# A change to a kernel

A Trainium2 kernel in Tile. Each change is traced through the code before it is run; then its result is given, and at the end why.

## The inputs

From the reference program:

~~~python
D_MODEL = 1024
BATCH = 1
SEQ = 512
DEPTH = 2
N_A_LAYERS = DEPTH // 2
N_B_LAYERS = DEPTH - N_A_LAYERS
D_SSM = D_MODEL
SSM_GROUP = 16
N_GROUPS = D_SSM // SSM_GROUP
STATE = 64
N_HEADS = 16
HEAD_DIM = 64
D_ATT = N_HEADS * HEAD_DIM
D_FF = 2816
CONV_W = 3
Q_BLOCK = 128
EPS = 1e-6
DT_MIN = 1e-3
DT_MAX = 1e-1
kernel_name = "yoco_s5_stickbreaking_convffn"
_drawn_inputs = setup_inputs
def setup_inputs(seed: int = 0) -> dict:
    key = jax.random.key(seed)
    ks = jax.random.split(key, 24)
    f32 = jnp.float32
    nrm = lambda k, shape, s: jax.random.normal(k, shape, f32) * s
    n_idx = jnp.arange(STATE, dtype=f32)
    return {
        "x": jax.random.normal(ks[0], (BATCH, SEQ, D_MODEL), f32),
        "norm_mix": 1.0 + nrm(ks[1], (DEPTH, D_MODEL), 0.02),
        "norm_ffn": 1.0 + nrm(ks[2], (DEPTH, D_MODEL), 0.02),
        "norm_kv": 1.0 + nrm(ks[3], (D_MODEL,), 0.02),
        "norm_final": 1.0 + nrm(ks[4], (D_MODEL,), 0.02),
        "ssm_w_in": nrm(ks[5], (N_A_LAYERS, D_MODEL, D_SSM), D_MODEL ** -0.5),
        "ssm_a_re": -0.5 * jnp.exp(nrm(ks[6], (N_A_LAYERS, N_GROUPS, STATE), 0.05)),
        "ssm_a_im": math.pi * n_idx + nrm(ks[7], (N_A_LAYERS, N_GROUPS, STATE), 0.01),
        "ssm_log_dt": jax.random.uniform(ks[8], (N_A_LAYERS, N_GROUPS), f32,
                                         minval=math.log(DT_MIN), maxval=math.log(DT_MAX)),
        "ssm_b_re": nrm(ks[9], (N_A_LAYERS, N_GROUPS, STATE, SSM_GROUP), (2 * SSM_GROUP) ** -0.5),
        "ssm_b_im": nrm(ks[10], (N_A_LAYERS, N_GROUPS, STATE, SSM_GROUP), (2 * SSM_GROUP) ** -0.5),
        "ssm_c_re": nrm(ks[11], (N_A_LAYERS, N_GROUPS, SSM_GROUP, STATE), (2 * STATE) ** -0.5),
        "ssm_c_im": nrm(ks[12], (N_A_LAYERS, N_GROUPS, SSM_GROUP, STATE), (2 * STATE) ** -0.5),
        "ssm_d": nrm(ks[13], (N_A_LAYERS, N_GROUPS, SSM_GROUP), 1.0),
        "ssm_w_glu": nrm(ks[14], (N_A_LAYERS, D_SSM, 2 * D_MODEL), D_SSM ** -0.5),
        "kv_w": nrm(ks[15], (D_MODEL, 2 * D_ATT), D_MODEL ** -0.5),
        "attn_w_q": nrm(ks[16], (N_B_LAYERS, D_MODEL, D_ATT), D_MODEL ** -0.5),
        "attn_w_o": nrm(ks[17], (N_B_LAYERS, D_ATT, D_MODEL), D_ATT ** -0.5),
        "ffn_w_up": nrm(ks[18], (DEPTH, D_MODEL, 2 * D_FF), D_MODEL ** -0.5),
        "ffn_conv_w": nrm(ks[19], (DEPTH, CONV_W, 1, D_FF), CONV_W ** -0.5),
        "ffn_conv_b": nrm(ks[20], (DEPTH, D_FF), 0.01),
        "ffn_w_down": nrm(ks[21], (DEPTH, D_FF, D_MODEL), D_FF ** -0.5),
    }
def setup_inputs(seed=0):
    import zlib
    import numpy as np
    out = dict(_drawn_inputs(seed))
    spreads = {}
    factors = {'norm_mix': 5.397,
     'norm_ffn': 2.792,
     'norm_kv': 5.365,
     'norm_final': 2.871,
     'ssm_a_re': 8.0,
     'ssm_b_re': 3.203,
     'ssm_b_im': 3.168,
     'ssm_c_re': 3.215,
     'ssm_c_im': 3.161,
     'ffn_conv_b': 8.0}
    for name, (base, spread) in spreads.items():
        noise = np.random.default_rng([zlib.crc32(name.encode()), seed]).standard_normal(out[name].shape)
        drawn = base * np.exp(spread * noise) if base else spread * noise
        out[name] = __import__('jax').numpy.asarray(drawn.astype(out[name].dtype))
    for name, factor in factors.items():
        out[name] = (out[name] * factor).astype(out[name].dtype)
    return out
~~~

## The kernel

This version passes the check below. Parts that the changes do not touch are left out, as marked.

~~~python
from contextlib import ExitStack
import concourse.bass as bass
import concourse.tile as tile
from concourse import mybir
from concourse._compat import with_exitstack
F32 = mybir.dt.float32
F32R = mybir.dt.float32r
I32 = mybir.dt.int32
AF = mybir.ActivationFunctionType
ALU = mybir.AluOpType
MUL, ADD, SUB, MAX, MIN = ALU.mult, ALU.add, ALU.subtract, ALU.max, ALU.min
PSUM = bass.MemoryType.PSUM
DRAM = bass.MemoryType.DRAM
P = 128
S = 512
KT = 8
NH = 16
FT = 22
FF_CHUNKS = ((0, 8), (8, 15), (15, 22))
EPS = 1e-6
AW = 22
MAGIC = 12582912.0
NMIX0, NFFN0, NKV, NMIX1, NFFN1, NFIN = range(6)
def bc(ap, axis, shape):
    return ap.unsqueeze(axis).to_broadcast(shape)
@with_exitstack
def trunk(ctx: ExitStack, tc: tile.TileContext, A, out):
    nc = tc.nc
    V, SC, PE, GP = nc.vector, nc.scalar, nc.tensor, nc.gpsimd
    const = ctx.enter_context(tc.tile_pool(name="const", bufs=1))
    wp = ctx.enter_context(tc.tile_pool(name="wp", bufs=3))
    tp = ctx.enter_context(tc.tile_pool(name="tp", bufs=42))
    sm = ctx.enter_context(tc.tile_pool(name="sm", bufs=2))
    ps = ctx.enter_context(tc.tile_pool(name="ps", bufs=8, space=PSUM))
    dr = ctx.enter_context(tc.tile_pool(name="dr", bufs=3, space=DRAM))
    def T(name, dt=F32):
        return tp.tile([P, S], dt, tag="t", name=name)
    def B(name):
        return ps.tile([P, S], F32, tag="b", name=name)
    def mm(o, lhsT, rhs, start, stop):
        PE.matmul(o, lhsT=lhsT, rhs=rhs, start=start, stop=stop, skip_group_check=True)
    def stt(o, a, s, b, op0, op1, eng=None):
        (eng or V).scalar_tensor_tensor(out=o, in0=a, scalar=s, in1=b, op0=op0, op1=op1)
    def tt(o, a, b, op, eng=None):
        (eng or V).tensor_tensor(out=o, in0=a, in1=b, op=op)
    def ts(o, a, s1, s2=None, op0=MUL, op1=None):
        if s2 is None:
            V.tensor_scalar(out=o, in0=a, scalar1=s1, scalar2=None, op0=op0)
        else:
            V.tensor_scalar(out=o, in0=a, scalar1=s1, scalar2=s2, op0=op0, op1=op1)
    x = const.tile([P, KT, S], F32, name="x")
    for k in range(KT):
        nc.sync.dma_start(out=x[:, k], in_=A["xT"][:, k])
    cst = const.tile([P, 6, KT], F32, name="gn")
    nc.scalar.dma_start(out=cst, in_=A["gn"])
    ident = const.tile([P, P], F32, name="ident")
    nc.scalar.dma_start(out=ident, in_=A["ident"])
    ones = const.tile([P, P], F32, name="ones")
    GP.memset(ones, 1.0)
    def gcol(i, k):
        return cst[:, i, k:k + 1]
    def load_split(src, cols, gain=None, name="w"):
        raw = wp.tile([P, 8 * P], F32, tag="raw", name=name + "r", bufs=4)[:, :cols * P]
        nc.sync.dma_start(out=raw, in_=src)
        if gain is not None:
            r3 = raw.rearrange("p (k n) -> p k n", n=P)
            tt(r3, r3, bc(cst[:, gain, :], 2, [P, KT, P]), MUL)
        hi = wp.tile([P, 8 * P], F32R, tag="hi", name=name + "h")[:, :cols * P]
        lo = wp.tile([P, 8 * P], F32R, tag="lo", name=name + "l")[:, :cols * P]
        SC.copy(out=hi, in_=raw)
        tt(lo, raw, hi, SUB)
        return hi, lo
    def gemm(bank, w, xs, first=True, last=True):
        hi, lo = w
        n = len(xs)
        for k, (xh, xl) in enumerate(xs):
            c = slice(k * P, (k + 1) * P)
            mm(bank, hi[:, c], xh, first and k == 0, False)
            mm(bank, hi[:, c], xl, False, False)
            mm(bank, lo[:, c], xh, False, last and k == n - 1)
    def split_x(k, gain, perm=False):
        xk = x[:, k]
        h, l = T("xh", F32R), T("xl", F32R)
        ho, lo_ = h, l
        if perm:
            xk = xk.rearrange("p (c j) -> p j c", j=8)
            ho = h.rearrange("p (j c) -> p j c", j=8)
            lo_ = l.rearrange("p (j c) -> p j c", j=8)
        if gain is None:
            SC.copy(out=ho, in_=xk)
            tt(lo_, xk, ho, SUB)
        else:
            SC.activation(out=ho, in_=xk, func=AF.Copy, scale=gcol(gain, k))
            stt(lo_, xk, gcol(gain, k), ho, MUL, SUB)
        return h, l
    class Stat:
        def __init__(self):
            self.acc = None
        def add(self, k):
            sq = T("sq")
            SC.activation(out=sq, in_=x[:, k], func=AF.Square)
            if self.acc is None:
                self.acc = sq
            else:
                tt(self.acc, self.acc, sq, ADD)
        def finish(self):
            b = B("stat")
            for i in range(4):
                mm(b[:, i:i + 1], self.acc[:, i * P:(i + 1) * P], ones[:, 0:1], True, True)
            v = sm.tile([P, 4], F32, name="sv")
            ts(v, b[:, 0:4], 1.0 / 1024.0, EPS, MUL, ADD)
            it = sm.tile([P, 4], I32, name="si")
            ts(it, v.bitcast(I32), 1, op0=ALU.logical_shift_right)
            f = sm.tile([P, 4], F32, name="sf")
            V.tensor_copy(out=f, in_=it)
            yi = sm.tile([P, 4], I32, name="sy")
            ts(yi, f, -1.0, 1597463007.0, MUL, ADD)
            r = sm.tile([P, 4], F32, name="sr0")
            V.tensor_copy(out=r, in_=yi.bitcast(F32))
            for n in range(3):
                q = sm.tile([P, 4], F32, name="sq2")
                tt(q, r, r, MUL)
                stt(q, q, -0.5, v, MUL, MUL)
                r2 = sm.tile([P, 4], F32, name=f"sr{n + 1}")
# ... lines 125 to 127 left out
            dg3 = dg.rearrange("p (a c) -> p a c", c=P)
            tt(dg3, bc(ident, 1, [P, 4, P]), bc(r, 2, [P, 4, P]), MUL)
            b2 = B("rbp")
            mm(b2, ones, dg, True, True)
            rb = T("rb")
            SC.copy(out=rb, in_=b2)
            return rb, r
    def s5(xs, rb, st_next):
        with tc.tile_pool(name="s5", bufs=1) as sp, ExitStack() as wctx:
            def L(name, shape, bufs=None, dt=F32):
                return sp.tile([P] + shape, dt, name=name, **({"bufs": bufs} if bufs else {}))
# ... lines 139 to 143 left out
            def T16(name):
                return T(name).rearrange("p (a h) -> p a h", h=16)
            br, bi, ci = T16("br"), T16("bi"), T16("ci")
            cr = L("cr", [32, 16])
# ... lines 148 to 151 left out
            pp = pctx.enter_context(tc.tile_pool(name="s5p", bufs=1))
            def s32(dt=F32):
                cnt[0] += 1
                return pp.tile([P, 32], dt, name=f"q{cnt[0]}")
            def op2(a, b, op):
                o = s32()
                tt(o, a, b, op)
                return o
            def exp_acc(z):
                zc, k, r, p = s32(), s32(), s32(), s32()
# ... lines 162 to 173 left out
                stt(o, p, 1.0, e.bitcast(F32), ADD, MUL)
                return o
            dt = exp_acc(ldt)
            mag = exp_acc(op2(are, dt, MUL))
# ... lines 178 to 220 left out
            def cmul(xr, xi, yr, yi, o_r, o_i, tmp):
                ta, tb = tmp
                tt(ta, xr, yr, MUL)
                tt(tb, xi, yi, MUL)
                tt(o_r, ta, tb, SUB)
                tt(ta, xr, yi, MUL)
                tt(tb, xi, yr, MUL)
                tt(o_i, ta, tb, ADD)
# ... lines 229 to 276 left out
            for half in range(2):
                hp = slice(16 * half, 16 * half + 16)
                tbh = tb[:, :, hp]
                for lv in range(6):
                    n = 1 << lv
                    sh = [P, 2, 16, n]
                    q1, q2 = (wp.tile([P, 8 * P], F32, tag="raw", name="tq", bufs=4)
# ... lines 284 to 290 left out
            sp2 = wctx.enter_context(tc.tile_pool(name="s5w", bufs=2))
            def v4(t, a=4):
                return t.rearrange("p (a b) -> p a b", a=a)
            sh8 = [P, 4, 8, 16]
            def v5(t):
                return t.rearrange("p (a e h) -> p a e h", a=4, e=8)
            ys = []
            for n in range(KT):
# ... lines 299 to 305 left out
                us = dr.tile([8, 16, 8, 64], F32, tag="us", name="us")
# ... lines 307 to 324 left out
                kx = sp2.tile([P, 240], F32, name="kx")
# ... lines 326 to 328 left out
                ksc = dr.tile([8, 16, 240], F32, tag="ks", name="ks")
                nc.sync.dma_start(out=ksc.rearrange("g h k -> (g h) k"), in_=kx)
                mt8 = sp2.tile([P, 8, 128], F32, name="m8")
# ... lines 332 to 343 left out
                for b_ in (bnr, bni):
# ... lines 345 to 347 left out
                    bt = T("bts")
                    SC.copy(out=bt, in_=pb)
                    bts.append(bt)
                vb = B("v")
                vb4 = vb.rearrange("p (r q c) -> p r q c", r=2, q=4)
                for ri in range(2):
                    for q in range(4):
                        for g2 in range(2):
                            mm(vb4[64 * g2:64 * g2 + 64, ri, q],
                               v4(bts[ri])[:, q, 64 * g2:64 * g2 + 64], u83[:, g2 * 4 + q], True, True)
                tc_, ts_ = tb[:, 0, pr].rearrange("p q c -> p (q c)"), tb[:, 1, pr].rearrange("p q c -> p (q c)")
                sh2 = [P, 2, 256]
                p1, p2 = T("p1"), T("p2")
                a1, a2 = v4(p1, 2), v4(p2, 2)
                tt(a1, v4(vb, 2), bc(tc_, 1, sh2), MUL)
                tt(a2, v4(vb, 2), bc(ts_, 1, sh2), MUL)
                wv = T("wv")
                tt(wv[:, 0:256], a1[:, 0], a2[:, 1], ADD)
                tt(wv[:, 256:512], a1[:, 1], a2[:, 0], SUB)
                rv = T("rv")
                m_ = sp2.tile([P, 256], F32, name="mt")
                m4 = v4(m_)
                GP.tensor_copy(out=m4, in_=bc(mg8[:, pr], 2, [P, 4, 64]))
                GP.memset(m4[:, :, 0:1].rearrange("p q o -> p (q o)"), 0.0)
                for ri in range(2):
                    c = slice(256 * ri, 256 * ri + 256)
                    V.tensor_tensor_scan(out=rv[:, c], data0=m_, data1=wv[:, c], initial=0.0, op0=MUL, op1=ADD)
                p1, p2 = T("p1"), T("p2")
                a1, a2 = v4(p1, 2), v4(p2, 2)
                tt(a1, v4(rv, 2), bc(tc_, 1, sh2), MUL)
                tt(a2, v4(rv, 2), bc(ts_, 1, sh2), MUL)
                xv = T("xv")
                xv4 = xv.rearrange("p (r q c) -> p r q c", r=2, q=4)
                GP.memset(xv4[:, :, :, 0:1].rearrange("p r q o -> p (r q) o"), 0.0)
                r1 = p1.rearrange("p (r q c) -> p r q c", r=2, q=4)
                r2_ = p2.rearrange("p (r q c) -> p r q c", r=2, q=4)
                tt(xv4[:, 0, :, 1:64], r1[:, 0, :, 0:63], r2_[:, 1, :, 0:63], SUB)
                tt(xv4[:, 1, :, 1:64], r1[:, 1, :, 0:63], r2_[:, 0, :, 0:63], ADD)
                yb = B("y")
                yb3 = v4(yb)
                for q in range(4):
                    for g2 in range(2):
                        mm(yb3[64 * g2:64 * g2 + 64, q], u83[:, g2 * 4 + q], mt8[:, 2 * q + g2], q == 0, False)
                for q in range(4):
                    for ri, cm in ((0, cmr), (1, cmn)):
                        for g2 in range(2):
                            rows = slice(64 * g2, 64 * g2 + 64)
                            mm(yb3[rows, q], xv4[rows, ri, q], v4(cm)[rows, q], False, ri == 1)
                y8 = T("y8")
                SC.activation(out=y8.rearrange("p (j q h) -> p q j h", q=4, j=8),
                              in_=yb.rearrange("p (q j h) -> p q j h", q=4, j=8), func=AF.Gelu_apprx_tanh)
                yt = B("yt")
                yt3 = v4(yt, 8)
                for j in range(8):
                    for g2 in range(2):
                        rows = slice(64 * g2, 64 * g2 + 64)
                        mm(yt3[rows, j], y8[rows, 64 * j:64 * j + 64], ident[rows, rows], True, True)
                yh, yl = T("yh", F32R), T("yl", F32R)
                SC.copy(out=yh, in_=yt)
                tt(yl, yt, yh, SUB)
                ys.append((yh, yl))
        for n in range(KT):
            wv_ = load_split(A["w_glu"][n, 0], 8, name="wv")
            bv = B("glv")
            gemm(bv, wv_, ys)
            wg_ = load_split(A["w_glu"][n, 1], 8, name="wg")
            bg = B("glg")
            gemm(bg, wg_, ys)
            sg = T("sg")
            SC.activation(out=sg, in_=bg, func=AF.Sigmoid)
            tt(sg, bv, sg, MUL)
            xn = x[:, n].rearrange("p (c j) -> p j c", j=8)
            tt(xn, xn, sg.rearrange("p (j c) -> p j c", j=8), ADD)
            st_next(n)
    def ffn(layer, xs, rb, st_next):
        cw = const.tile([P, FT, 4], F32, name=f"cw{layer}")
        nc.scalar.dma_start(out=cw, in_=A["conv"][layer])
        for ci, (f0, f1) in enumerate(FF_CHUNKS):
            acts = []
            for f in range(f0, f1):
                wg = load_split(A["w_up"][layer, f, 0], 8, name="wg")
                bg = B("fg")
                gemm(bg, wg, xs)
                wu = load_split(A["w_up"][layer, f, 1], 8, name="wu")
                bu = B("fu")
                gemm(bu, wu, xs)
                g = T("g")
                tt(g, bg, rb, MUL)
                acc = T("acc")
                SC.activation(out=acc, in_=g, func=AF.Identity, scale=cw[:, f, 2:3], bias=cw[:, f, 3:4])
                stt(acc[:, 1:], g[:, :S - 1], cw[:, f, 1:2], acc[:, 1:], MUL, ADD)
                stt(acc[:, 2:], g[:, :S - 2], cw[:, f, 0:1], acc[:, 2:], MUL, ADD)
                s = T("s")
                SC.activation(out=s, in_=acc, func=AF.Silu)
                u = T("u")
                tt(u, bu, rb, MUL)
                tt(u, u, s, MUL)
                ah, al = T("ah", F32R), T("al", F32R)
                SC.copy(out=ah, in_=u)
                tt(al, u, ah, SUB)
                acts.append((ah, al))
            for n in range(KT):
                w = load_split(A["w_dn"][layer, n][:, f0 * P:f1 * P], f1 - f0, name="wd")
                bd = B("fd")
                gemm(bd, w, acts)
                tt(x[:, n], x[:, n], bd, ADD)
                if ci == len(FF_CHUNKS) - 1:
                    st_next(n)
    def attention(xs, rb, rtok, st_next):
        with tc.tile_pool(name="at", bufs=1) as ap:
            tri = ap.tile([P, P], F32R, name="tri")
            onr = ap.tile([P, P], F32R, name="onr")
            idr = ap.tile([P, P], F32R, name="idr")
            mkr = ap.tile([P, P], F32R, name="mkr")
            for t, n in ((tri, "ntri"), (onr, "nones"), (idr, "ident"), (mkr, "mask")):
                raw = T("cr")
                nc.scalar.dma_start(out=raw[:, 0:P], in_=A[n])
                V.tensor_copy(out=t, in_=raw[:, 0:P])
            lnexp = tc.keep_in_program_order(SC.preload_act_table_set("natural_log_exp_and_others"))
            def W2(name, dt=F32):
                return ap.tile([P, S], dt, tag="aw", name=name, bufs=AW)
            def proj_kq(pair):
                res = []
                for nm, gain, sc in (("w_k", NKV, 1.0), ("w_q", NMIX1, 0.125)):
                    w = load_split(A[nm][pair], 8, gain=gain, name=nm)
                    b = B(nm)
                    gemm(b, w, xs)
                    t = T("kq")
                    stt(t, b, sc, rb, MUL, MUL)
                    h, l = T("kqh", F32R), T("kql", F32R)
                    SC.copy(out=h, in_=t)
                    tt(l, t, h, SUB)
                    res.append((h, l))
                    yield res
            def proj_v(pair):
                w = load_split(A["w_v"][pair], 8, gain=NKV, name="w_v")
                b = B("v")
                vv = ap.tile([P, 4, 2, P], F32R, tag="vv", name="vv", bufs=2)
                for half in range(2):
                    for i in (2 * half, 2 * half + 1):
                        c = slice(i * P, i * P + P)
                        for k, (xh, xl) in enumerate(xs):
                            kc = slice(k * P, k * P + P)
                            mm(b[:, c], xh[:, c], w[0][:, kc], i == 0 and k == 0, False)
                            mm(b[:, c], xh[:, c], w[1][:, kc], False, False)
                            mm(b[:, c], xl[:, c], w[0][:, kc], False, k == KT - 1)
                    if half == 1:
                        t = T("vt")
                        t3 = t.rearrange("p (i n) -> p i n", n=P)
                        tt(t3, b.rearrange("p (i n) -> p i n", n=P), bc(rtok, 2, [P, 4, P]), MUL)
                        for e in range(2):
                            hp = slice(64 * e, 64 * e + 64)
                            lp = slice(64 - 64 * e, 128 - 64 * e)
                            src = t3[:, :, 64 * e:64 * e + 64]
                            SC.copy(out=vv[:, :, e, hp], in_=src)
                            tt(vv[:, :, e, lp], src, vv[:, :, e, hp], SUB)
                    yield vv
            width = {0: 512, 1: 384, 2: 256, 3: 128}
            place = {0: (2, 0), 1: (0, 0), 3: (0, 384), 2: (1, 0)}
            banks = ((512, (1, 3)), (256, (2,)), (512, (0,)))
            class Head:
                def __init__(self, e, res, ot):
                    self.e, self.res, self.ot = e, res, ot
                    self.rows = slice(64 * e, 64 * e + 64)
                def at(self, kb, skip=0):
                    i, c0 = place[kb]
                    return self.z[i][:, c0 + skip * P:c0 + width[kb]]
                def scores(self):
                    (kh, kl), (qh, ql) = self.res["kq"]
                    rows = self.rows
                    self.z = [B(f"z{i}") for i in range(3)]
                    for kb in (1, 3, 2, 0):
                        o = self.at(kb)
                        kc = slice(kb * P, kb * P + P)
                        q = slice(kb * P, S)
                        mm(o, kh[rows, kc], qh[rows, q], kb != 3, False)
                        mm(o, kh[rows, kc], ql[rows, q], False, False)
                        mm(o, kl[rows, kc], qh[rows, q], False, False)
                        mm(o[:, 0:P], idr, mkr, False, False)
                def softplus(self):
                    ts_ = [W2("t")[:, :wd] for wd, _ in banks]
                    zs = [z[:, :wd] for z, (wd, _) in zip(self.z, banks)]
                    with tc.issue_after(lnexp.ins):
                        for t, z in zip(ts_, zs):
                            SC.activation(out=t, in_=z, func=AF.Abs)
                        for t in ts_:
                            SC.activation(out=t, in_=t, func=AF.Exp, scale=-1.0)
                        for t in ts_:
                            SC.activation(out=t, in_=t, func=AF.Ln, bias=1.0)
                    self.L = []
                    for t, z, (wd, _) in zip(ts_, zs, banks):
                        stt(t, z, 0.0, t, MAX, ADD)
                        lh, ll = W2("lh", F32R), W2("ll", F32R)
                        V.tensor_copy(out=lh[:, :wd], in_=t)
                        tt(ll[:, :wd], t, lh[:, :wd], SUB)
                        self.L.append((lh, ll))
                def cumulate(self):
                    for i, (wd, kbs) in enumerate(banks):
                        for kb in kbs:
                            c0 = place[kb][1]
                            for l in self.L[i]:
                                src = l[:, c0:c0 + width[kb]]
                                mm(self.at(kb), tri, src, False, False)
                                for k0 in range(kb):
                                    mm(self.at(k0, kb - k0), onr, src, False, False)
                def weights(self):
                    self.w = []
                    for z, (wd, _) in zip(self.z, banks):
                        w, wh, wl = W2("w"), W2("wh", F32R), W2("wl", F32R)
                        with tc.issue_after(lnexp.ins):
                            SC.activation(out=wh[:, :wd], in_=z[:, :wd], func=AF.Exp)
                            SC.activation(out=w[:, :wd], in_=z[:, :wd], func=AF.Exp)
                        tt(wl[:, :wd], w[:, :wd], wh[:, :wd], SUB)
                        self.w.append((wh, wl))
                def values(self):
                    ob = B("ob")
                    first = True
                    for i, (wd, kbs) in enumerate(banks):
                        for kb in kbs:
                            c0 = place[kb][1]
                            for wx in self.w[i]:
                                mm(ob[:, kb * P:S], self.res["v"][:, kb, self.e], wx[:, c0:c0 + width[kb]],
                                   first, kb == 0)
                                first = False
                    e, rows = self.e, self.rows
                    tl = W2("ol")
                    lrows = slice(64 - 64 * e, 128 - 64 * e)
                    SC.copy(out=tl[rows], in_=ob[lrows])
                    tt(self.ot[rows], ob[rows], tl[rows], ADD)
            def dense(pair):
                res = {}
                if pair >= 8:
                    for _ in range(4):
                        yield res
                    return
                kq, v = proj_kq(pair), proj_v(pair)
                for g, nm in ((kq, "kq"), (kq, "kq"), (v, "v"), (v, "v")):
                    res[nm] = next(g)
                    yield res
            for res in dense(0):
                pass
            os_ = []
            def new_heads(res):
                ot = T("o")
                os_.append(ot)
                return [Head(e, res, ot) for e in range(2)]
            heads = new_heads(res)
            heads[0].scores()
            heads[0].softplus()
            for pair in range(8):
                filler = dense(pair + 1)
                for e in range(2):
                    cur = heads[e]
                    if e == 0:
                        nxt = heads[1]
                        nxt.scores()
                    elif pair < 7:
                        nheads = new_heads(res)
                        nxt = nheads[0]
                        nxt.scores()
                    else:
                        nxt = None
                    cur.cumulate()
                    cur.weights()
                    if nxt is not None:
                        nxt.softplus()
                    res = next(filler)
                    cur.values()
                    res = next(filler)
                if pair < 7:
                    heads = nheads
            osp = []
            for ot in os_:
                oh, ol = T("oh", F32R), T("ol", F32R)
                SC.copy(out=oh, in_=ot)
                tt(ol, ot, oh, SUB)
                osp.append((oh, ol))
        for n in range(KT):
            w = load_split(A["w_o"][n], 8, name="wo")
            b = B("wo")
            gemm(b, w, osp)
            tt(x[:, n], x[:, n], b, ADD)
            st_next(n)
    class Next:
        def __init__(self, gain, split=True):
            self.st, self.gain, self.xs, self.split = Stat(), gain, [], split
        def __call__(self, n):
            self.st.add(n)
            if self.split:
                self.xs.append(split_x(n, self.gain))
    n0 = Next(NMIX0, split=False)
    xs = []
    for k in range(KT):
        n0(k)
        xs.append(split_x(k, NMIX0, perm=True))
    rb, _ = n0.st.finish()
    stages = A.get("stages", 4)
    nx = Next(NFFN0)
    s5(xs, rb, nx)
    if stages > 1:
        rb, _ = nx.st.finish()
        n2 = Next(None)
        ffn(0, nx.xs, rb, n2)
        if stages > 2:
            rb, rtok = n2.st.finish()
            n3 = Next(NFFN1)
            attention(n2.xs, rb, rtok, n3)
            if stages > 3:
                rb, _ = n3.st.finish()
                n4 = Next(None, split=False)
                ffn(1, n3.xs, rb, n4)
                rb, _ = n4.st.finish()
                for k in range(KT):
                    y = T("yo")
                    stt(y, x[:, k], gcol(NFIN, k), rb, MUL, MUL)
                    nc.sync.dma_start(out=out[:, k], in_=y)
                return
    for k in range(KT):
        nc.sync.dma_start(out=out[:, k], in_=x[:, k])
def _arrays(i):
    import numpy as np
    def units(w):
        k, n = w.shape
        return w.reshape(k // P, P, n // P, P).transpose(2, 1, 0, 3).reshape(n // P, P, k)
    def perm(n):
        return np.arange(n).reshape(8, 4, 2, 16).transpose(0, 2, 1, 3).reshape(-1)
    def states(a):
        return a.reshape(32, 2, 64, -1).transpose(1, 2, 0, 3).reshape(P, 32, -1)
    g = np.stack([i["norm_mix"][0], i["norm_ffn"][0], i["norm_kv"], i["norm_mix"][1], i["norm_ffn"][1], i["norm_final"]])
    pm = perm(1024)
    a = {}
    a["xT"] = i["x"][0].T.reshape(KT, P, S).transpose(1, 0, 2)
    a["gn"] = g.reshape(6, KT, P).transpose(2, 0, 1)
    a["w_in"] = units(i["ssm_w_in"][0][:, pm])
    wg = i["ssm_w_glu"][0][pm]
    a["w_glu"] = np.stack([units(wg[:, :1024]), units(wg[:, 1024:])], 1)
    a["a_re"] = states(i["ssm_a_re"][0])[:, :, 0]
    a["a_im"] = states(i["ssm_a_im"][0])[:, :, 0]
    a["ldt"] = states(np.broadcast_to(i["ssm_log_dt"][0][:, None], (64, 64)))[:, :, 0]
    a["b_re"] = states(i["ssm_b_re"][0])
    a["b_im"] = states(i["ssm_b_im"][0])
    a["c_re"] = states(i["ssm_c_re"][0].transpose(0, 2, 1))
    a["c_im"] = states(i["ssm_c_im"][0].transpose(0, 2, 1))
    a["sd"] = i["ssm_d"][0].reshape(8, P).T
    a["eye16"] = np.tile(np.eye(16, dtype=np.float32), (8, 1))
    a["ident"] = np.eye(P, dtype=np.float32)
    a["ntri"] = -np.tril(np.ones((P, P), np.float32))
    a["nones"] = -np.ones((P, P), np.float32)
    a["mask"] = np.tril(np.ones((P, P), np.float32)) * np.float32(-1e30)
    a["w_k"] = units(i["kv_w"][:, :1024])
    a["w_v"] = units(i["kv_w"][:, 1024:])
    a["w_q"] = units(i["attn_w_q"][0])
    a["w_o"] = units(i["attn_w_o"][0])
    up = i["ffn_w_up"]
    a["w_up"] = np.stack([np.stack([units(up[l][:, :2816]), units(up[l][:, 2816:])], 1) for l in range(2)])
    a["w_dn"] = np.stack([units(i["ffn_w_down"][l]) for l in range(2)])
    cv = np.concatenate([i["ffn_conv_w"][:, :, 0, :], i["ffn_conv_b"][:, None, :]], 1)
    a["conv"] = cv.reshape(2, 4, FT, P).transpose(0, 3, 2, 1)
    return {k: np.ascontiguousarray(v) for k, v in a.items()}
def kernel(**inputs):
    import numpy as _np
    import concourse.bacc as _bacc
    from concourse.bass_utils import run_bass_kernel_spmd as _run
    nc = _bacc.Bacc("TRN2", target_bir_lowering=False, num_devices=1)
    arrays, aps = {}, {}
    for name, a in _arrays({k: _np.asarray(v) for k, v in inputs.items()}).items():
        arrays[f"in_{name}"] = a
        aps[name] = nc.dram_tensor(f"in_{name}", a.shape, mybir.dt.from_np(a.dtype), kind="ExternalInput").ap()
    out = nc.dram_tensor("out_y", (P, KT, S), F32, kind="ExternalOutput").ap()
# ... lines 717 to 719 left out
    y = r.results[0]["out_y"]
    return _np.ascontiguousarray(y.transpose(1, 0, 2).reshape(1024, S).T)[None]
~~~

## The check

Each version is built for the chip and then run in the instruction-level simulator with its race detector on. The run must end, and the outputs must be finite and agree with the reference within bounds. A version can fail by a data race, a semaphore race, a deadlock, NaN or inf, wrong values, a read of memory that it has not written, or a refusal by the build. The simulator fills memory that was never written with NaN and refuses most reads of bytes that still belong to an earlier tile. Tile gives a tile its slot at its first write; tiles of one tag take their slots in the order in which the code first writes them, while other ready work may be reordered; a deadlock over slots is found when the kernel is built. The race detector takes semaphore waits and drains, with what follows from them, as order. Queue order serves between TensorE's matmuls and transposes, except in the row-tile case below; on another engine it does not order a compute instruction's write after an earlier compute instruction's read, whatever the distance. It also counts as data races, when nothing orders them, two engines on one PSUM bank and 32-partition quadrant, reads included; two matmuls from different row tiles of one tiling mode into one bank and quadrant; and two Pool instructions in which different Q7 cores both read or both write the same 16 partitions, the cores being counted from each operand's start partition. A wait on an engine's compute instruction covers its earlier compute instructions. Most reads of SBUF or PSUM bytes last written under another tensor's name are refused, padding included.

## Change 1, to the kernel above

~~~diff
--- before.py
+++ after.py
@@ -63,21 +63,24 @@
         raw = wp.tile([P, 8 * P], F32, tag="raw", name=name + "r", bufs=4)[:, :cols * P]
         nc.sync.dma_start(out=raw, in_=src)
         if gain is not None:
-            r3 = raw.rearrange("p (k n) -> p k n", n=P)
-            tt(r3, r3, bc(cst[:, gain, :], 2, [P, KT, P]), MUL)
+            i, ks = gain if isinstance(gain, tuple) else (gain, slice(0, KT))
+            g = cst[:, i, ks]
+            n = ks.stop - ks.start
+            r3 = raw.rearrange("p (k n) -> p k n", k=n)
+            tt(r3, r3, bc(g, 2, [P, n, 8 * P // n]), MUL)
         hi = wp.tile([P, 8 * P], F32R, tag="hi", name=name + "h")[:, :cols * P]
         lo = wp.tile([P, 8 * P], F32R, tag="lo", name=name + "l")[:, :cols * P]
         SC.copy(out=hi, in_=raw)
         tt(lo, raw, hi, SUB)
         return hi, lo
-    def gemm(bank, w, xs, first=True, last=True):
+    def gemm(bank, w, xs, k0=0, k1=KT):
         hi, lo = w
-        n = len(xs)
-        for k, (xh, xl) in enumerate(xs):
+        for k in range(k0, min(k1, len(xs))):
+            xh, xl = xs[k]
             c = slice(k * P, (k + 1) * P)
-            mm(bank, hi[:, c], xh, first and k == 0, False)
+            mm(bank, hi[:, c], xh, k == 0, False)
             mm(bank, hi[:, c], xl, False, False)
-            mm(bank, lo[:, c], xh, False, last and k == n - 1)
+            mm(bank, lo[:, c], xh, False, k == k1 - 1)
     def split_x(k, gain, perm=False):
         xk = x[:, k]
         h, l = T("xh", F32R), T("xl", F32R)
@@ -458,72 +461,84 @@
             tri = ap.tile([P, P], F32R, name="tri")
             onr = ap.tile([P, P], F32R, name="onr")
             idr = ap.tile([P, P], F32R, name="idr")
-            mkr = ap.tile([P, P], F32R, name="mkr")
-            for t, n in ((tri, "ntri"), (onr, "nones"), (idr, "ident"), (mkr, "mask")):
+            mkr = ap.tile([P, 2 * P], F32R, name="mkr")
+            for t, n, wd in ((tri, "ntri", P), (onr, "nones", P), (idr, "ident", P), (mkr, "mask", 2 * P)):
                 raw = T("cr")
-                nc.scalar.dma_start(out=raw[:, 0:P], in_=A[n])
-                V.tensor_copy(out=t, in_=raw[:, 0:P])
+                nc.scalar.dma_start(out=raw[:, 0:wd], in_=A[n])
+                V.tensor_copy(out=t, in_=raw[:, 0:wd])
             lnexp = tc.keep_in_program_order(SC.preload_act_table_set("natural_log_exp_and_others"))
             def W2(name, dt=F32):
                 return ap.tile([P, S], dt, tag="aw", name=name, bufs=AW)
             def proj_kq(pair):
-                res = []
+                kq[pair] = []
                 for nm, gain, sc in (("w_k", NKV, 1.0), ("w_q", NMIX1, 0.125)):
                     w = load_split(A[nm][pair], 8, gain=gain, name=nm)
                     b = B(nm)
-                    gemm(b, w, xs)
+                    gemm(b, w, xs, k1=4)
+                    yield
+                    gemm(b, w, xs, k0=4)
                     t = T("kq")
                     stt(t, b, sc, rb, MUL, MUL)
                     h, l = T("kqh", F32R), T("kql", F32R)
                     SC.copy(out=h, in_=t)
                     tt(l, t, h, SUB)
-                    res.append((h, l))
-                    yield res
-            def proj_v(pair):
-                w = load_split(A["w_v"][pair], 8, gain=NKV, name="w_v")
-                b = B("v")
-                vv = ap.tile([P, 4, 2, P], F32R, tag="vv", name="vv", bufs=2)
+                    kq[pair].append((h, l))
+                    yield
+            def proj_v(quad):
+                ws = [load_split(A["w_v"][quad, i], 8, name="w_v",
+                                 gain=(NKV, slice(4 * i, 4 * i + 4))) for i in range(2)]
+                vv = vvs[quad] = ap.tile([P, 4, 4, P], F32R, tag="vv", name="vv", bufs=2)
                 for half in range(2):
-                    for i in (2 * half, 2 * half + 1):
+                    b = B("v")
+                    for a in range(2):
+                        i = 2 * half + a
                         c = slice(i * P, i * P + P)
+                        o = b[:, 256 * a:256 * a + 256]
                         for k, (xh, xl) in enumerate(xs):
-                            kc = slice(k * P, k * P + P)
-                            mm(b[:, c], xh[:, c], w[0][:, kc], i == 0 and k == 0, False)
-                            mm(b[:, c], xh[:, c], w[1][:, kc], False, False)
-                            mm(b[:, c], xl[:, c], w[0][:, kc], False, k == KT - 1)
-                    if half == 1:
-                        t = T("vt")
-                        t3 = t.rearrange("p (i n) -> p i n", n=P)
-                        tt(t3, b.rearrange("p (i n) -> p i n", n=P), bc(rtok, 2, [P, 4, P]), MUL)
-                        for e in range(2):
-                            hp = slice(64 * e, 64 * e + 64)
-                            lp = slice(64 - 64 * e, 128 - 64 * e)
-                            src = t3[:, :, 64 * e:64 * e + 64]
-                            SC.copy(out=vv[:, :, e, hp], in_=src)
-                            tt(vv[:, :, e, lp], src, vv[:, :, e, hp], SUB)
-                    yield vv
+                            wh, wl = (t.rearrange("p (k n) -> p k n", n=256)[:, k % 4] for t in ws[k // 4])
+                            mm(o, xh[:, c], wh, a == 0 and k == 0, False)
+                            mm(o, xh[:, c], wl, False, False)
+                            mm(o, xl[:, c], wh, False, k == KT - 1)
+                        if a == 0:
+                            yield
+                    t = T("vt")
+                    tt(t.rearrange("p (i n) -> p i n", n=256), b.rearrange("p (i n) -> p i n", n=256),
+                       bc(rtok[:, 2 * half:2 * half + 2], 2, [P, 2, 256]), MUL)
+                    t5 = t.rearrange("p (i q e d) -> p i q e d", i=2, q=2, e=2)
+                    d5 = vv[:, 2 * half:2 * half + 2].rearrange("p i (q e) n -> p i q e n", e=2)
+                    for e in range(2):
+                        hp = slice(64 * e, 64 * e + 64)
+                        lp = slice(64 - 64 * e, 128 - 64 * e)
+                        src = t5[:, :, :, e]
+                        SC.copy(out=d5[:, :, :, e, hp], in_=src)
+                        tt(d5[:, :, :, e, lp], src, d5[:, :, :, e, hp], SUB)
+                    yield
+            kq, vvs = {}, {}
             width = {0: 512, 1: 384, 2: 256, 3: 128}
-            place = {0: (2, 0), 1: (0, 0), 3: (0, 384), 2: (1, 0)}
-            banks = ((512, (1, 3)), (256, (2,)), (512, (0,)))
+            place = {0: (2, 0), 3: (0, 0), 1: (0, 128), 2: (1, 0)}
+            banks = ((512, (3, 1)), (256, (2,)), (512, (0,)))
             class Head:
-                def __init__(self, e, res, ot):
-                    self.e, self.res, self.ot = e, res, ot
+                def __init__(self, pair, e, ot):
+                    self.pair, self.e, self.ot = pair, e, ot
                     self.rows = slice(64 * e, 64 * e + 64)
                 def at(self, kb, skip=0):
                     i, c0 = place[kb]
                     return self.z[i][:, c0 + skip * P:c0 + width[kb]]
                 def scores(self):
-                    (kh, kl), (qh, ql) = self.res["kq"]
+                    (kh, kl), (qh, ql) = kq[self.pair]
                     rows = self.rows
                     self.z = [B(f"z{i}") for i in range(3)]
-                    for kb in (1, 3, 2, 0):
+                    for kb in (3, 1, 2, 0):
                         o = self.at(kb)
                         kc = slice(kb * P, kb * P + P)
                         q = slice(kb * P, S)
-                        mm(o, kh[rows, kc], qh[rows, q], kb != 3, False)
+                        mm(o, kh[rows, kc], qh[rows, q], kb != 1, False)
                         mm(o, kh[rows, kc], ql[rows, q], False, False)
                         mm(o, kl[rows, kc], qh[rows, q], False, False)
-                        mm(o[:, 0:P], idr, mkr, False, False)
+                        if kb == 1:
+                            mm(self.z[0][:, 0:2 * P], idr, mkr, False, False)
+                        elif kb != 3:
+                            mm(o[:, 0:P], idr, mkr[:, 0:P], False, False)
                 def softplus(self):
                     ts_ = [W2("t")[:, :wd] for wd, _ in banks]
                     zs = [z[:, :wd] for z, (wd, _) in zip(self.z, banks)]
@@ -543,11 +558,11 @@
                         self.L.append((lh, ll))
                 def cumulate(self):
                     for i, (wd, kbs) in enumerate(banks):
-                        for kb in kbs:
-                            c0 = place[kb][1]
-                            for l in self.L[i]:
+                        for l in self.L[i]:
+                            mm(self.z[i][:, :wd], tri, l[:, :wd], False, False)
+                            for kb in kbs:
+                                c0 = place[kb][1]
                                 src = l[:, c0:c0 + width[kb]]
-                                mm(self.at(kb), tri, src, False, False)
                                 for k0 in range(kb):
                                     mm(self.at(k0, kb - k0), onr, src, False, False)
                 def weights(self):
@@ -563,10 +578,10 @@
                     ob = B("ob")
                     first = True
                     for i, (wd, kbs) in enumerate(banks):
-                        for kb in kbs:
+                        for kb in kbs[::-1]:
                             c0 = place[kb][1]
                             for wx in self.w[i]:
-                                mm(ob[:, kb * P:S], self.res["v"][:, kb, self.e], wx[:, c0:c0 + width[kb]],
+                                mm(ob[:, kb * P:S], vvs[self.pair // 2][:, kb, 2 * (self.pair % 2) + self.e], wx[:, c0:c0 + width[kb]],
                                    first, kb == 0)
                                 first = False
                     e, rows = self.e, self.rows
@@ -574,60 +589,64 @@
                     lrows = slice(64 - 64 * e, 128 - 64 * e)
                     SC.copy(out=tl[rows], in_=ob[lrows])
                     tt(self.ot[rows], ob[rows], tl[rows], ADD)
-            def dense(pair):
-                res = {}
-                if pair >= 8:
-                    for _ in range(4):
-                        yield res
-                    return
-                kq, v = proj_kq(pair), proj_v(pair)
-                for g, nm in ((kq, "kq"), (kq, "kq"), (v, "v"), (v, "v")):
-                    res[nm] = next(g)
-                    yield res
-            for res in dense(0):
+            def out_proj(n, k0, k1):
+                if k0 == 0:
+                    wos[n] = load_split(A["w_o"][n], 8, name="wo"), B("wo")
+                w, b = wos[n]
+                gemm(b, w, osp, k0=k0, k1=k1)
+            def stream():
+                for pair in range(1, 8):
+                    yield from proj_kq(pair)
+                    if pair % 2 == 0:
+                        yield from proj_v(pair // 2)
+                for k in range(7):
+                    split_o(k)
+                for n in range(2):
+                    out_proj(n, 0, 4)
+                    yield
+                    out_proj(n, 4, 7)
+                    yield
+                while True:
+                    yield
+            def split_o(k):
+                oh, ol = T("oh", F32R), T("ol", F32R)
+                SC.copy(out=oh, in_=os_[k])
+                tt(ol, os_[k], oh, SUB)
+                osp.append((oh, ol))
+            os_, osp, wos = [], [], {}
+            for _ in proj_kq(0):
                 pass
-            os_ = []
-            def new_heads(res):
-                ot = T("o")
-                os_.append(ot)
-                return [Head(e, res, ot) for e in range(2)]
-            heads = new_heads(res)
-            heads[0].scores()
-            heads[0].softplus()
-            for pair in range(8):
-                filler = dense(pair + 1)
-                for e in range(2):
-                    cur = heads[e]
-                    if e == 0:
-                        nxt = heads[1]
-                        nxt.scores()
-                    elif pair < 7:
-                        nheads = new_heads(res)
-                        nxt = nheads[0]
-                        nxt.scores()
-                    else:
-                        nxt = None
-                    cur.cumulate()
-                    cur.weights()
-                    if nxt is not None:
-                        nxt.softplus()
-                    res = next(filler)
-                    cur.values()
-                    res = next(filler)
-                if pair < 7:
-                    heads = nheads
-            osp = []
-            for ot in os_:
-                oh, ol = T("oh", F32R), T("ol", F32R)
-                SC.copy(out=oh, in_=ot)
-                tt(ol, ot, oh, SUB)
-                osp.append((oh, ol))
-        for n in range(KT):
-            w = load_split(A["w_o"][n], 8, name="wo")
-            b = B("wo")
-            gemm(b, w, osp)
-            tt(x[:, n], x[:, n], b, ADD)
-            st_next(n)
+            for _ in proj_v(0):
+                pass
+            fill = stream()
+            next(fill)
+            def head(i):
+                if i % 2 == 0:
+                    os_.append(T("o"))
+                return Head(i // 2, i % 2, os_[-1])
+            cur = head(0)
+            cur.scores()
+            cur.softplus()
+            for i in range(16):
+                nxt = head(i + 1) if i < 15 else None
+                cur.cumulate()
+                cur.weights()
+                next(fill)
+                if nxt:
+                    nxt.scores()
+                    nxt.softplus()
+                next(fill)
+                cur.values()
+                next(fill)
+                cur = nxt
+            split_o(7)
+            for n in range(KT):
+                if n < 2:
+                    out_proj(n, 7, 8)
+                else:
+                    out_proj(n, 0, 8)
+                tt(x[:, n], x[:, n], wos[n][1], ADD)
+                st_next(n)
     class Next:
         def __init__(self, gain, split=True):
             self.st, self.gain, self.xs, self.split = Stat(), gain, [], split
@@ -693,9 +712,9 @@
     a["ident"] = np.eye(P, dtype=np.float32)
     a["ntri"] = -np.tril(np.ones((P, P), np.float32))
     a["nones"] = -np.ones((P, P), np.float32)
-    a["mask"] = np.tril(np.ones((P, P), np.float32)) * np.float32(-1e30)
+    a["mask"] = np.tile(np.tril(np.ones((P, P), np.float32)) * np.float32(-1e30), (1, 2))
     a["w_k"] = units(i["kv_w"][:, :1024])
-    a["w_v"] = units(i["kv_w"][:, 1024:])
+    a["w_v"] = i["kv_w"][:, 1024:].reshape(2, 4, P, 4, 256).transpose(3, 0, 2, 1, 4).reshape(4, 2, P, 1024)
     a["w_q"] = units(i["attn_w_q"][0])
     a["w_o"] = units(i["attn_w_o"][0])
     up = i["ffn_w_up"]
~~~

### Trace

1. The diff in order.
- `load_split`: gain may be a tuple. The view becomes `k=n`, over tag "raw".
- `gemm`: range `k0..k1`, start only at k == 0, stop only at k == k1-1.
- `mkr`: [P, 256], with "mask" tiled twice on the host.
- `proj_kq`: four yields per pair, with its bank open across a yield. Results go to `kq[pair]`.
- `proj_v`: per two pairs, two weight tiles, two banks, four yields. `vv` is [P,4,4,P], bufs 2.
- `place`/`banks`: kb 3 at column 0 and kb 1 at column 128 of z0. One mask matmul covers both.
- `cumulate`: one `tri` matmul per bank and l. `values`: kbs reversed, V taken from `vvs`.
- `stream`, `split_o`, `out_proj`, and a main loop with three `next(fill)` per head replace `dense`. `w_v` is laid out again.

2. `load_split`. For `(NKV, slice(0,4))`, g is [P,4], raw is viewed as [P,4,256], and bc gives [P,4,256]. For an integer gain n = 8, giving [P,8,128] as before. Host `w_v`: 1024 rows split (2,4,128), columns (4,256), transposed to (quad, half of k, p, k, n), so tile i, view k % 4 holds k = 4i + k%4. The gain slice `4*i:4*i+4` matches.

3. `gemm` with 7 activations in the ffn: `min(8, 7)` ends at k = 6, so stop is never True. Does that matter? Attention's z banks already run with stop False throughout and are read by ScalarE. The Trainium skill's PSUM page says `last_mm` behaves as 0x0. The data is unchanged.

4. Start flags in z0. The order is 3, 1, 2, 0. kb 3 starts and writes columns 0:128; kb 1 (`kb != 1` False) writes 128:512 over cleared bits, so its first matmul overwrites and the next two add. The mask over 0:256 then lands on kb 3's only block and kb 1's diagonal block. Both already hold data with bits set, so it adds. kb 2 and kb 0 have their own banks and start them. Correct.

5. `cumulate`: `tri` over all 512 columns of z0 equals the two separate ones. The `onr` sources use c0 = 0 for kb 3 and 128 for kb 1. `at(k0, kb-k0)` for kb 3, k0 1 gives columns 128+256:512, width 128, equal to the source. Good.
`values`: reversed gives kb 1, 3, 2, 0. kb 1 starts and covers 128:512; kb 0 later overwrites 0:128 where bits are clear and adds elsewhere. Good.

6. `proj_v`: a = 0 starts the bank; a = 1 writes columns 256:512 over cleared bits. `t5[:, :, :, e]` is [P,2,2,64], and `d5[:, :, :, e, hp]` is [P,2,2,64]. Index 2*(pair%2)+e matches (q e). GpSimd is not used. Legal.

7. Numbering the yields. proj_kq: 2 names × 2 yields = 4. proj_v: 2 halves × 2 = 4. Pairs 1..7 give 28, pairs 2, 4, 6 add 12: 40 in all. Call 1 is before the loop; iteration i makes calls 2+3i, 3+3i, 4+3i.

8. Is `kq[p]` complete before scores? Pair 1 is done at yield 4, and head 2 scores after call 5 (i = 1). Pair 2: 8, head 4 after call 11. Pair 4: 20, head 8 after 23. Pair 6: 32, head 12 after 35. Pair 7: 40, head 14 after call 41 (i = 13). All in time. `vvs[1]` ends at 12, and head 4's values come after call 15; `vvs[2]` ends at 24, used after 27; `vvs[3]` ends at 36, used after 39. `vv` slots: quad 2 reuses quad 0's slot at about call 22 (i = 6), whose last reader is head 3. Closed.

9. When does `split_o` run? Call 41 resumes after yield 40 and executes `for k in range(7): split_o(k)`, then `out_proj(0, 0, 4)`. Call 41 = 2 + 3·13, the first `next(fill)` of iteration 13. What has been written to `os_[6]` by then? It belongs to pair 6, heads 12 and 13. Head 12 (`e` = 0) wrote rows 0:64 by `tt(self.ot[rows], ob[rows], tl[rows], ADD)` in iteration 12. Head 13 is `cur` in iteration 13, and its `cur.values()` stands after the second `next(fill)`, call 42. So rows 64:128 of `os_[6]` have no writer in the program before `SC.copy(out=oh, in_=os_[k])` reads all 128 partitions.

10. Could Tile move head 13's write ahead of that read? Dependencies follow the traced order: the copy is traced first, so the later write is a write after read and waits for it. `tt(ol, os_[k], oh, SUB)` reads the same rows. `os_[6]` takes a "t" slot at head 12's write. By then many "t" tiles have cycled through the 42 slots, so rows 64:128 hold an earlier tile's bytes, or NaN if the slot is fresh. Either way the read is refused. k = 0..5 are complete by i = 11, so only k = 6 fails.

11. Could a slot deadlock stop the build first? Tag "t" near call 40: xs 16, rb 1, o 7, kq of two pairs 8, temporaries: about 33 of 42. Afterwards xs is released and osp adds 14: about 31. Banks: wos 2, next z 3, current z freed by `weights` ahead of the next scores, ob 1: at most 8 needed at once. "hi": two held by wos or by ws, a third free for the other loads. No cycle.

12. Space, in bytes per partition, during attention. const: 16384+192+512+512+352+352 = 18304. wp: (4+3+3)·4096 = 40960. tp: 42·2048 = 86016. sm: nine small tags, 576 if padded to 32 bytes. at: 3·512+1024+22·2048+2·8192 = 64000. Sum 209856, against about 208 KiB: about 3,000 left. The allocation of `dg` is in left-out lines. If it sits in `sm` with two buffers the sum passes the limit; if it is a "t" tile it fits. That cannot be settled from the printed lines.

13. Weighing. The read in step 9 is certain on every schedule, since trace order fixes it. A build refusal over space depends on an unseen line. A slot deadlock and wrong PSUM flags were closed. The forecast is that the build goes through and the simulator refuses the read of `os_[6]` rows 64:128, not yet written by head 13.

Verdict before the run: it reads memory that it has not written, or goes out of bounds (chance of passing: 3 in 100).

### Result

The version read memory that it had not written, or went out of bounds.

~~~text
RuntimeError: Attempt to read data for sbuf tensor o_7285 (id: 1241) accessed memory that's potentially conflicting with
  - kqh_6503 (line 37, id: 1110)
~~~

## Trying a fix

Step 9 found it: `o_7285` is `os_[6]`, and `kqh_6503` is the earlier "t" tile whose bytes still fill rows 64:128. `split_o(6)` must follow head 13's `cur.values()`, so it belongs in call 43. `out_proj(n, 4, 7)` must follow it, since `gemm` would silently skip a missing `osp[6]`.

~~~diff
--- before.py
+++ after.py
@@ -600,9 +600,11 @@
                     if pair % 2 == 0:
                         yield from proj_v(pair // 2)
-                for k in range(7):
+                for k in range(6):
                     split_o(k)
                 for n in range(2):
                     out_proj(n, 0, 4)
                     yield
+                split_o(6)
+                for n in range(2):
                     out_proj(n, 4, 7)
                     yield
~~~

Calls 41 and 42 use only `osp[0]` to `osp[3]`. Call 43 follows `cur.values()` of iteration 13, so both halves of `os_[6]` are written before the split. The second "wo" bank opens one call earlier: two "wo", three current z and three next z make eight, and `weights` lets the current z go before `ob`. Two weight pairs are held of three slots. The remaining risk is a hidden fault in values or order after this read. Chance of passing: 88 in 100.

The patched version passed the check.

The run confirms that the read is gone and the values are within bounds; the patched version was not run on a chip. The patch cures the fault: `split_o(6)` is traced after both 64-row writes of `os_[6]`. It keeps all of the change: `split_o(6)` moves from call 41 to call 43, `out_proj(0, 4, 7)` from call 42 to call 43, and `out_proj(1, 0, 4)` from call 43 to call 42. `min(k1, len(xs))` in `gemm` still drops missing activations without a word and would be worth tightening.

## Why change 1 failed

The deciding rule is the check's: most reads of bytes that still belong to an earlier tile are refused. Before the change the split loop stood after the whole loop over pairs, so each `ot` had both its 64-row halves written before `SC.copy(out=oh, in_=ot)` read it.

A chip would be harmed (not run): the code traces the copy before the write, so `w_o` would be applied to stale numbers for one head.

The trace in hindsight. The forecast was right. Steps 7 and 9 decided it, and their count of 40 yields and the call numbers in step 8 hold.

The message shows the first case of step 10, an earlier tile's bytes.

Step 12 rested on the left-out allocation of `dg`; its sum of 209856 bytes recounts. The run got past the build, which settles that space doubt and the slot deadlock doubt of step 11 for this version. The trace named no second fault. The flag arguments of steps 3 to 5 are not tested by the failing result, but the patched version keeps those lines and passed with values within bounds.

To carry over. When work is moved into a generator advanced at fixed points of a loop, number its yields against the loop's calls, and check that each tile it reads whole has had every partial write, here both 64-row halves, traced before that call.
